# A change to a kernel

A Trainium2 kernel in Tile. Each change is traced through the code before it is run; then its result is given, and at the end why.

## The inputs

From the reference program:

~~~python
D_MODEL = 1024
BATCH = 1
SEQ = 512
DEPTH = 1
CTX_LEN = 256
GRID_W = 64
EPS = 1e-6
N_MOD = 9
D_FF = 2816
GLA_HEADS = 4
GLA_DK = D_MODEL // 8
GLA_DV = D_MODEL // 4
GLA_RANK = 16
GLA_TAU = 16.0
GLA_CHUNK = 64
DIFF_HEADS = 8
DIFF_DH = D_MODEL // 16
Q_BLOCK = 128
ROPE_BASE = 10000.0
GLA_QK = GLA_HEADS * GLA_DK
GLA_V = GLA_HEADS * GLA_DV
DIFF_QK = DIFF_HEADS * 2 * DIFF_DH
DIFF_V = DIFF_HEADS * 2 * DIFF_DH
IN_SPLITS = (GLA_QK, GLA_QK, GLA_V, GLA_V, 2 * GLA_RANK, DIFF_QK, DIFF_QK, DIFF_V, 2 * D_MODEL)
IN_COLS = 2 * GLA_QK + 2 * GLA_V + 2 * GLA_RANK + 2 * DIFF_QK + DIFF_V + 2 * D_MODEL
kernel_name = 'hybrid_gla_diffattn_macaron_dit'
_drawn_inputs = setup_inputs
def setup_inputs(seed: int = 0) -> dict:
    key = jax.random.key(seed)
    ks = jax.random.split(key, 30)
    f32 = jnp.float32
    def nrm(k, shape, scale):
        return jax.random.normal(k, shape, f32) * scale
    def gain(k, shape):
        return 1.0 + 0.02 * jax.random.normal(k, shape, f32)
    L = DEPTH
    return {
        'x': nrm(ks[0], (BATCH, SEQ, D_MODEL), 1.0),
        'c': nrm(ks[1], (BATCH, D_MODEL), 1.0),
        'ctx': nrm(ks[2], (BATCH, CTX_LEN, D_MODEL), 1.0),
        'c_ctx': nrm(ks[3], (D_MODEL,), 1.0),
        'w_ada': nrm(ks[4], (L, D_MODEL, N_MOD * D_MODEL), 0.5 * D_MODEL ** -0.5),
        'b_ada': nrm(ks[5], (L, N_MOD * D_MODEL), 0.02),
        'ffn1_norm': gain(ks[6], (L, D_MODEL)),
        'ffn1_w1': nrm(ks[7], (L, D_MODEL, D_FF), D_MODEL ** -0.5),
        'ffn1_w3': nrm(ks[8], (L, D_MODEL, D_FF), D_MODEL ** -0.5),
        'ffn1_w2': nrm(ks[9], (L, D_FF, D_MODEL), D_FF ** -0.5),
        'mix_norm': gain(ks[10], (L, D_MODEL)),
        'w_in': nrm(ks[11], (L, D_MODEL, IN_COLS), D_MODEL ** -0.5),
        'gla_gate_w2': nrm(ks[12], (L, 2, GLA_RANK, GLA_QK), GLA_RANK ** -0.5),
        'gla_gate_b': nrm(ks[13], (L, 2, GLA_QK), 0.1),
        'gla_out_norm': gain(ks[14], (L, GLA_V)),
        'diff_lambda': nrm(ks[15], (L, 4, DIFF_DH), 0.1),
        'diff_out_norm': gain(ks[16], (L, DIFF_V)),
        'w_branch_gla': nrm(ks[17], (L, GLA_V, D_MODEL), GLA_V ** -0.5),
        'w_branch_diff': nrm(ks[18], (L, DIFF_V, D_MODEL), DIFF_V ** -0.5),
        'w_out': nrm(ks[19], (L, D_MODEL, D_MODEL), D_MODEL ** -0.5),
        'ffn2_norm': gain(ks[20], (L, D_MODEL)),
        'ffn2_w1': nrm(ks[21], (L, D_MODEL, D_FF), D_MODEL ** -0.5),
        'ffn2_w3': nrm(ks[22], (L, D_MODEL, D_FF), D_MODEL ** -0.5),
        'ffn2_w2': nrm(ks[23], (L, D_FF, D_MODEL), D_FF ** -0.5),
        'final_norm': gain(ks[24], (D_MODEL,)),
    }
def setup_inputs(seed=0):
    import zlib
    import numpy as np
    out = dict(_drawn_inputs(seed))
    spreads = {}
    factors = {'ffn1_norm': 8.0,
     'mix_norm': 8.0,
     'gla_gate_w2': 2.75,
     'gla_gate_b': 8.0,
     'gla_out_norm': 25.507,
     'diff_lambda': 4.778,
     'diff_out_norm': 64.0,
     'ffn2_norm': 33.562,
     'final_norm': 8.032}
    for name, (base, spread) in spreads.items():
        noise = np.random.default_rng([zlib.crc32(name.encode()), seed]).standard_normal(out[name].shape)
        drawn = base * np.exp(spread * noise) if base else spread * noise
        out[name] = jnp.asarray(drawn.astype(out[name].dtype))
    for name, factor in factors.items():
        out[name] = (out[name] * factor).astype(out[name].dtype)
    return out
~~~

## The kernel

This version passes the check below. Parts that the changes do not touch are left out, as marked.

~~~python
import math
from contextlib import ExitStack
import numpy as np
import concourse.bass as bass
import concourse.tile as tile
from concourse import mybir
from concourse.masks import make_identity
F32 = mybir.dt.float32
F32R = mybir.dt.float32r
I32 = mybir.dt.int32
U8 = mybir.dt.uint8
AF = mybir.ActivationFunctionType
ALU = mybir.AluOpType
AX = mybir.AxisListType
PSUM = bass.MemoryType.PSUM
DRAM = bass.MemoryType.DRAM
P = 128
D = 1024
KT = D // P
TL = 512
TC = 256
T = TL + TC
# ... lines 23 to 28 stand in the diff
NL = 7
CK = 128
NCK = TL // CK
CW = CK + 1
PW = NCK * CW + TC + 1
C0 = NCK * CW
WPRI = 30
RB, WB = 2, 3
NH = 5
HN = TL // 2
HF = [(0, HN), (HN, HN)]
LAM_INIT = 0.8 - 0.6 * math.exp(-0.3 * 0)
V_BADA = 0
V_FFN1 = 72
V_MIX = 80
V_FFN2 = 88
V_FIN = 96
V_GLA = 104
V_DIFF = 112
V_GB = 120
VW = 128
def layer(tc, a, out, dump=None, stop=None):
    nc = tc.nc
    V, S, G, PE, SY = nc.vector, nc.scalar, nc.gpsimd, nc.tensor, nc.sync
    es = ExitStack()
    def pool(name, bufs=1, **kw):
        return es.enter_context(tc.tile_pool(name=name, bufs=bufs, **kw))
    cst = pool("cst")
    wp = pool("wp")
    hp = pool("hp")
    ps = pool("ps", space=PSUM)
    dr = pool("dr", space=DRAM)
    def big(nm):
        return ps.tile([P, 1024], F32, tag="big", name=nm, bufs=2)
    def sm(nm):
        return ps.tile([P, 512], F32, tag="sm", name=nm, bufs=2)
    def gm(nm):
        return ps.tile([P, 512], F32, tag="gm", name=nm, bufs=2)
    uid = [0]
    def u(s):
        uid[0] += 1
        return f"{s}{uid[0]}"
    def dbg(name, ap):
        if dump is not None and name in dump:
            SY.dma_start(dump[name], ap)
    ident = cst.tile([P, P], F32, name="ident")
    make_identity(nc, ident)
    ones = cst.tile([P, P], F32, name="ones")
    V.memset(ones, 1.0)
    vec = cst.tile([P, VW], F32, name="vec")
# ... lines 79 to 88 stand in the diff
        raw = wp.tile([P, 1024], F32, tag="raw", name=u("raw"), bufs=RB)
        hi = pl.tile([P, wt], F32R, tag="whi", name=u("whi"), bufs=n)
        lo = pl.tile([P, wt], F32R, tag="wlo", name=u("wlo"), bufs=n)
        with tc.high_priority(offset=WPRI):
            SY.dma_start(raw[:, :w], src)
            S.activation(hi[:, :w], raw[:, :w], AF.Copy)
            ld = (eng or V).tensor_tensor(lo[:, :w], raw[:, :w], hi[:, :w].bitcast(F32), op=ALU.subtract)
        loaded[0] = ld.ins
        return hi, lo
    def mm3(out_, wh, wl, xh, xlo, first, last):
# ... lines 99 to 109 stand in the diff
        for i in which:
            V.tensor_tensor(mods[:, m0 * 8:m1 * 8, i], mods[:, m0 * 8:m1 * 8, i],
                            vec[:, V_BADA + m0 * 8:V_BADA + m1 * 8], op=ALU.add)
# ... lines 113 to 118 stand in the diff
        V.tensor_scalar(y.bitcast(I32), y.bitcast(I32), -1, 0x5F3759DF, op0=ALU.mult, op1=ALU.add)
        for _ in range(3):
            V.scalar_tensor_tensor(t, y, -0.5, y, op0=ALU.mult, op1=ALU.mult)
            V.tensor_tensor(t, t, v, op=ALU.mult)
            V.scalar_tensor_tensor(y, t, 1.5, y, op0=ALU.add, op1=ALU.mult)
    class Rms:
        def __init__(self, pool_, n):
            self.p, self.n, self.c = pool_, n, 0
            self.acc = pool_.tile([P, n], F32, tag="acc", name=u("acc"), bufs=2)
        def square(self):
            self.c += 1
            if self.c == 1:
                return self.acc
            self.sq = self.p.tile([P, self.n], F32, tag="sq", name=u("sq"), bufs=2)
            return self.sq
        def add(self, ap, eng=V):
            sq = self.square()
            S.activation(sq, ap, AF.Square)
# ... lines 137 to 146 stand in the diff
        def scale(self, start=None):
            nt = self.n // P
            pv = sm(u("pv"))
            with tc.issue_after(start) if start else ExitStack():
                for t in range(nt):
                    for i, q in enumerate((self.acc, self.sq)):
                        PE.matmul(pv[:, t:t + 1], q[:, t * P:(t + 1) * P], ones[:, 0:1], start=i == 0, stop=i == 1)
            v = self.p.tile([P, nt], F32, tag="rv", name=u("v"), bufs=2)
            y = self.p.tile([P, nt], F32, tag="ry", name=u("y"), bufs=2)
            V.tensor_scalar(v, pv[:, :nt], 1.0 / D, EPS, op0=ALU.mult, op1=ALU.add)
            newton(self.p, y, v, [P, nt], "nw")
            return y
        def finish(self, R, start=None, after=None):
            if not callable(R):
                R = lambda t, R=R: R[:, t * P:(t + 1) * P]
            nt = self.n // P
            y = self.scale(start)
            with tc.issue_after(after()) if after else ExitStack():
                for t in range(nt):
                    dg = self.p.tile([P, P], F32, tag="dg", name=u("dg"), bufs=3)
                    V.tensor_scalar(dg, ident, y[:, t:t + 1], None, op0=ALU.mult)
                    mm = PE.matmul(R(t), ones, dg, start=True, stop=True)
            return mm.ins
    def mod_h(pool_, x_, R, k, m, i, ai, hh, hl):
        n = x_.shape[-1]
        h = pool_.tile([P, n], F32, tag="h", name=u("h"), bufs=2)
        sh = mods[:, m * 8 + k, i:i + 1]
        V.scalar_tensor_tensor(h, x_, modA[:, ai, k:k + 1], R, op0=ALU.mult, op1=ALU.mult)
        S.activation(hh, h, AF.Identity, bias=sh)
        V.scalar_tensor_tensor(hl, h, sh, hh.bitcast(F32), op0=ALU.add, op1=ALU.subtract)
    class Parts:
        def __init__(self, lat_, ctx=None):
            self.lat, self.ctx = lat_, ctx
        def at(self, i, k, o0, n):
            if o0 < TL:
                return self.lat[i][:, k, o0:o0 + n]
            return self.ctx[:, i, k, o0 - TL:o0 - TL + n]
    def lat_parts():
        return [hp.tile([P, KT, TL], F32R, tag=t, name=u(t)) for t in ("hH", "hL")]
    def new_h():
        return Parts(lat_parts(), hp.tile([P, 2, KT, TC], F32R, tag="hC", name=u("hC")))
    def mm_k(dst, w, h, k, segs):
        wh, wl = w
        ks = slice(k * P, (k + 1) * P)
        for o0, n in segs:
            PE.matmul(dst(o0, n), wl[:, ks], h.at(0, k, o0, n), start=(k == 0), stop=False)
        for i in (1, 0):
            for o0, n in segs:
                mm = PE.matmul(dst(o0, n), wh[:, ks], h.at(i, k, o0, n), start=False,
                               stop=(k == KT - 1 and i == 0))
        return mm.ins
    class Ffn:
        def __init__(self, w13, w2, h, segs):
            self.w13, self.w2, self.h, self.segs = w13, w2, h, segs
# ... lines 201 to 221 stand in the diff
                sl = slice(o0, o0 + n)
                S.activation(s[:, sl], pts[0][:, sl], AF.Silu)
            for o0, n in parts:
                sl = slice(o0, o0 + n)
                self.mark = V.tensor_tensor(g[:, sl], s[:, sl], pts[1][:, sl], op=ALU.mult).ins
                S.activation(gh[:, sl], g[:, sl], AF.Copy)
                V.tensor_tensor(gl[:, sl], g[:, sl], gh[:, sl].bitcast(F32), op=ALU.subtract)
            self.ring[f] = (gh, gl)
        def down_w(self, f0, nf, m, eng=None, hold=None):
            off = f0 * D + m * nf * P
            return wload(self.w2[:, off:off + nf * P], nf * P, eng, hold)
        def down(self, f0, nf, m, parts, w=None):
            wh, wl = w or self.down_w(f0, nf, m)
            for x_, o0, n, gt in parts:
                pt = gm(u("dn"))
                for j in range(nf):
                    ks = slice(j * P, (j + 1) * P)
                    gh, gl = self.ring[f0 + j]
                    mm3(pt[:, :n], wh[:, ks], wl[:, ks], gh[:, o0:o0 + n], gl[:, o0:o0 + n], j == 0, j == nf - 1)
                mm = V.scalar_tensor_tensor(x_, pt[:, :n], gt, x_, op0=ALU.mult, op1=ALU.add)
            return mm.ins
        def run(self, first, parts, extra=None):
            prev = None
            for f0, nf in CHUNKS:
                for j in range(nf):
                    if f0 + j >= first:
                        self.up(f0 + j)
                    mark = self.mark
                    if j == 0 and prev is not None:
                        for m in range(KT):
                            mark = self.down(*prev, m, parts(m))
                    if extra is not None:
                        with tc.issue_after(mark):
# ... lines 255 to 277 stand in the diff
        def ada_sum(k):
# ... lines 279 to 285 stand in the diff
                mm = PE.matmul(pa[g:g + 32, :256], scT[:, kk, :], aw[:, kk, :], start=kk < 4, stop=kk >= 4,
                               tile_position=(0, g))
            ars[k] = sp_.tile([P, 256], F32, tag="ar", name=u("ar"), bufs=3)
            S.activation(ars[k], pa[:, :256], AF.Copy)
            return mm.ins
        def ada_mods(k):
            pm = sm(u("pm"))
            for q in range(2):
                PE.transpose(pm[:, q * P:(q + 1) * P], ars[k][:, q * P:(q + 1) * P], ident)
            mt = sp_.tile([P, 2, 2], F32, tag="mt", name=u("mt"), bufs=3)
            V.tensor_reduce(mt, pm[:, :256].rearrange("p (q g i) -> p q i g", q=2, g=4)[:, :, 0:2, :], axis=AX.X,
                            op=ALU.add)
            for q in range(2):
                G.tensor_scalar(mods[:, 8 * q + k, :], mt[:, q, :],
                                vec[:, V_BADA + 8 * q + k:V_BADA + 8 * q + k + 1], None, op0=ALU.add)
            G.tensor_scalar(modA[:, 0:2, k], mods[:, 8 + k, :], 1.0, vec[:, V_FFN1 + k:V_FFN1 + k + 1],
                            op0=ALU.add, op1=ALU.mult)
        def ahead():
# ... lines 304 to 349 stand in the diff
    mod_scale(3, V_MIX, 4, 1)
    mod_scale(4, V_FFN2, 7, 0)
# ... lines 352 to 371 stand in the diff
    dbg("c1", xc)
    ffn_es.close()
    if stop == "ffn1":
        n2_es.close()
        xs1.close()
        es.close()
        return
    xsp = dr.tile([P, KT, TL], F32, name="xsp")
    SY.dma_start(xsp, xl)
    mgd = dr.tile([16, P, TL], F32, name="mgd")
    def gemm_lat(blks, eng=None):
        ws = [wload(a["win"][b], eng=eng) for b in blks]
        pts = [gm(u("pl")) for _ in blks]
        for k in range(KT):
            for w, pt in zip(ws, pts):
                mm_k(lambda o0, n: pt[:, o0:o0 + n], w, hx, k, [(0, TL)])
        return pts
    def mgate(pool_, tag, j, eng=None):
        pt, = gemm_lat([49 + j], eng)
        t = pool_.tile([P, TL], F32, tag=tag, name=u("mg"), bufs=2)
        S.activation(t, pt, AF.Tanh, scale=0.5)
        SY.dma_start(mgd[j], t)
    yp_es = ExitStack()
    ydp = yp_es.enter_context(tc.tile_pool(name="ydp", bufs=1))
    yD = ydp.tile([P, DH, TL], F32, tag="y0", name="yD")
    def gemm_fm(blk):
        w = wload(a["win"][blk])
        pl = gm(u("pl"))
        pc = sm(u("pc"))
        for k in range(KT):
            mm_k(lambda o0, n: pl if o0 == 0 else pc[:, :n], w, hx, k, [(0, TL), (TL, TC)])
        return pl, pc
    def tm_items(blk, nt, consume):
        w = []
        def item(t2):
            if not w:
                w.extend(wload(a["win"][blk + i]) for i in range(2))
            pt = gm(u("ptm"))
            for t in (t2, t2 + 1):
                o_ = pt[:, (t - t2) * 256:(t - t2 + 1) * 256]
                for k in range(KT):
                    wh, wl = w[k // 4]
                    cs = slice((k % 4) * 256, (k % 4 + 1) * 256)
                    f, l = k == 0, k == KT - 1
                    th, tl = [hx.at(q, k, t * P, P) for q in range(2)]
                    PE.matmul(o_, tl, wh[:, cs], start=f, stop=False)
                    PE.matmul(o_, th, wl[:, cs], start=False, stop=False)
                    PE.matmul(o_, th, wh[:, cs], start=False, stop=l)
            consume(t2, pt)
# ... lines 421 to 423 left out
        for _ in gen:
# ... lines 425 to 429 left out
    with tc.tile_pool(name="lmp", bufs=1) as lp:
# ... lines 431 to 439 left out
    with tc.tile_pool(name="dqp", bufs=1) as dq:
# ... lines 441 to 443 left out
        def rope(src, dst, scale):
# ... lines 445 to 449 left out
            dst = t1 if dst is None else dst
# ... lines 451 to 464 left out
        def diff_k(blk):
            pl, pc = gemm_fm(blk)
# ... lines 467 to 473 left out
            for c in range(2):
                r, o_ = slice(c * 64, (c + 1) * 64), slice((1 - c) * 64, (2 - c) * 64)
# ... lines 476 to 478 left out
        def diff_items(un, st):
# ... lines 480 to 484 left out
            def fv0():
                st["v"] = tuple(dp.tile([P, 6, 256], F32R, tag=t, name=u(t), bufs=2) for t in ("vh", "vl"))
# ... lines 487 to 495 left out
        def attend(un, st):
# ... lines 497 to 529 left out
            def value(i2):
                ah, al = aT[i2]
                hh, half = i2 // 2, i2 % 2
# ... lines 533 to 551 left out
        st = {}
        for hh, pl in enumerate(gemm_lat([0, 1], G)):
# ... lines 554 to 562 left out
        dp = df_es.enter_context(tc.tile_pool(name="dfp", bufs=1))
# ... lines 564 to 566 left out
        for un in range(1, 4):
# ... lines 568 to 582 left out
        for un in range(3):
# ... lines 584 to 599 left out
    gi = gc_es.enter_context(tc.tile_pool(name="gip", bufs=1))
# ... lines 601 to 609 left out
        pt = gm(u("pb"))
# ... lines 611 to 620 left out
    lp = lr_es.enter_context(tc.tile_pool(name="lrp", bufs=1, side="right"))
# ... lines 622 to 629 left out
    pl, pc = gemm_fm(48)
# ... lines 631 to 642 left out
        R = sm(u("Rd"))
# ... lines 644 to 683 left out
        st = {}
# ... lines 685 to 705 left out
    st, its = gla_items(0)
# ... lines 707 to 725 left out
    with tc.tile_pool(name="glp", bufs=1) as gp:
        IT = 1.0 / 16.0
        def gla_core(hd, st, tail):
# ... lines 729 to 813 left out
            def outs(hf):
# ... lines 815 to 817 left out
                ss = gp.tile([P, 2], F32, tag="ss", name=u("ss"), bufs=2)
                vv = gp.tile([P, 2], F32, tag="vv", name=u("vv"), bufs=2)
                rr = gp.tile([P, 2], F32, tag="rr", name=u("rr"), bufs=2)
                for c in range(2):
                    ch = 2 * hf + c
                    o_ = op[:, c, :]
# ... lines 824 to 834 left out
            def flips(hf):
# ... lines 836 to 842 left out
                for et in range(2):
                    S.activation(yG[:, 2 * hd + et, hs], tp[:, et * 256:(et + 1) * 256], AF.Copy,
                                 scale=gG[:, 2 * hd + et:2 * hd + et + 1])
# ... lines 846 to 867 left out
        for hd in range(GH):
# ... lines 869 to 884 left out
            st = nst
# ... lines 886 to 893 left out
    xp = xs2.enter_context(tc.tile_pool(name="xp2", bufs=1, side="right"))
    xl = xp.tile([P, KT, TL], F32, name="xl2")
# ... lines 896 to 898 left out
    with tc.tile_pool(name="brp", bufs=1, side="right") as bp:
# ... lines 900 to 908 left out
    hx = Parts(lat_parts())
    w0 = hp.tile([P, 2, 2, D], F32R, tag="hC", name="w0")
# ... lines 911 to 913 left out
    def w_out(h, m):
        o0, n = HF[h]
        sl = slice(o0, o0 + n)
        w = wo[m] if m < len(wo) else wload(a["wout"][m], eng=G if h and m % 2 else None)
        pt = gm(u("po"))
        for k in range(KT):
            mm = mm_k(lambda o_, n_: pt[:, :n_], w, Parts((zh, zl)), k, [(o0, n)])
# ... lines 921 to 924 left out
    def norm3(h, start, after):
        o0, n = HF[h]
        R = sm(u("R3"))
# ... lines 928 to 931 left out
    def up_half(f, h):
        w, _, ds = up2[f]
        for k in range(KT):
            for i in range(2):
                mm = mm_k(ds[i], w[i], f2.h, k, [HF[h]])
        return mm
    for m in range(KT):
        w_out(0, m)
        if m in (4, 6):
            i = m // 2 - 2
            raw = wp.tile([P, 1024], F32, tag="raw", name=u("raw"), bufs=RB)
# ... lines 943 to 952 left out
    if stop == "mix":
        xs2.close()
        es.close()
        return
    with tc.tile_pool(name="ffn2", bufs=1) as fp:
        f2.fp = fp
# ... lines 959 to 961 left out
        f2.run(2, lambda m: [(xl[:, m, :], 0, TL, gate[:, 3, m:m + 1])])
        out_f = out[0].rearrange("(p k t) -> p k t", p=P, k=KT)
        out_t = out[1].rearrange("(t p d) -> t p d", p=P, d=D)
        held = []
        xg = hp.tile([P, KT, TL], F32, tag="hH", name="xg")
        for o0, n in HF:
            sl = slice(o0, o0 + n)
            rf = Rms(n3, n)
            for m in range(KT):
                if o0 == 0:
                    held.append(f2.down_w(*CHUNKS[-1], m, hold=(fp, KT)))
                f2.down(*CHUNKS[-1], m, [(xl[:, m, sl], o0, n, gate[:, 3, m:m + 1])], held[m])
                rf.add(xl[:, m, sl])
                S.activation(xg[:, m, sl], xl[:, m, sl], AF.Copy, scale=vec[:, V_FIN + m:V_FIN + m + 1])
            if o0:
                tok = [big(u("tok")) for _ in range(n // P)]
                def flip(ks):
                    for k in ks:
                        for t, pt in enumerate(tok):
                            mm = PE.transpose(pt[:, k * P:(k + 1) * P], xg[:, k, o0 + t * P:o0 + (t + 1) * P], ident)
                    return mm.ins
                y = rf.scale(flip(range(4)))
                flip(range(4, KT))
                for t, pt in enumerate(tok):
                    for hs in (slice(0, D // 2), slice(D // 2, D)):
                        o = fp.tile([P, D // 2], F32, tag="ft", name=u("ft"), bufs=4)
                        if t % 2 == 0:
                            V.tensor_scalar(o, pt[:, hs], y[:, t:t + 1], None, op0=ALU.mult)
                        else:
                            S.activation(o, pt[:, hs], AF.Copy, scale=y[:, t:t + 1])
                        SY.dma_start(out_t[t][:, hs], o)
                break
            R = sm(u("Rf"))
            rf.finish(R)
            for k in range(0, KT, 2):
                o = fp.tile([P, 2, n], F32, tag="fo", name=u("fo"), bufs=4)
                V.tensor_tensor(o, xg[:, k:k + 2, sl], R[:, None, :n].to_broadcast([P, 2, n]), op=ALU.mult)
                SY.dma_start(out_f[:, k:k + 2], o)
    xs2.close()
# ... lines 1001 to 1016 stand in the diff
    r["ada01"] = g["w_ada"][0][:, :2 * D].reshape(KT, P, 2, KT, P).transpose(3, 1, 0, 2, 4).reshape(KT, P, KT, 256)
    r["ada"] = g["w_ada"][0][:, 2 * D:].T.reshape(56, P, D)
    gb = g["gla_gate_b"][0].reshape(8, P).T
    r["vecs"] = np.concatenate([_cols(g["b_ada"][0]), _cols(g["ffn1_norm"][0]), _cols(g["mix_norm"][0]),
                                _cols(g["ffn2_norm"][0]), _cols(g["final_norm"]), _cols(g["gla_out_norm"][0]),
# ... lines 1022 to 1028 stand in the diff
    def tm(wc):
        return wc.reshape(2, 4, P, 256).transpose(0, 2, 1, 3).reshape(2, P, D)
    blocks = []
    for i in range(4):
        s = slice(i * 256, (i + 1) * 256)
        blocks += [_fm(dq[:, s], 2), _fm(dk[:, s], 2), tm(dv[:, s])]
    for i in range(4):
        s, s2 = slice(i * P, (i + 1) * P), slice(i * 256, (i + 1) * 256)
        blocks += [_fm(gq[:, s], 1), _fm(gk[:, s], 1), tm(gv[:, s2]), tm(gg[:, s2])]
    blocks += [_fm(np.concatenate([lr] * 4, axis=1), 1), _fm(mg, 16)]
    r["win"] = np.concatenate(blocks, axis=0)
    r["wbr"] = np.concatenate([_fm(g["w_branch_gla"][0], 8), _fm(g["w_branch_diff"][0], 8)], axis=0)
    r["wout"] = _fm(g["w_out"][0], 8)
    w2 = g["gla_gate_w2"][0]
    st = np.zeros((4, 2, 16, 2, 512), np.float32)
    for d in range(2):
        st[:, d, :, d, :] = w2[d]
    r["gw2"] = st.reshape(P, 1024)
    r["dlam"] = g["diff_lambda"].reshape(1, 256)
    t = np.arange(TL)
    inv = np.float32(10000.0) ** (-np.arange(16, dtype=np.float32) / np.float32(16))
    ang = np.stack([(t // 64).astype(np.float32)[None, :] * inv[:, None],
                    (t % 64).astype(np.float32)[None, :] * inv[:, None]])
    co, si = np.cos(ang), np.sin(ang)
    cos = np.stack([co, co], axis=1).reshape(64, TL)
    sin = np.stack([-si, si], axis=1).reshape(64, TL)
    r["rope"] = np.stack([np.tile(cos, (2, 1)), np.tile(sin, (2, 1))], axis=1)
    i = np.arange(P)
    r["msk"] = np.stack([((i[:, None] // (2 * h) == i[None, :] // (2 * h)) &
                          (i[:, None] // h != i[None, :] // h)) for h in (64, 32, 16, 8, 4, 2, 1)],
                        axis=1).astype(np.float32)
    selb = np.zeros((8, 8, P), np.float32)
    selb[np.arange(8), np.arange(8), :] = 1.0
    r["selb"] = selb
    return {k: np.ascontiguousarray(v) for k, v in r.items()}
def kernel(**inputs):
    import concourse.bacc as bacc
    from concourse.bass_utils import run_bass_kernel_spmd
    arrays = arrange(inputs)
    nc = bacc.Bacc("TRN2", target_bir_lowering=False, num_devices=1)
    aps = {k: nc.dram_tensor(k, v.shape, mybir.dt.from_np(v.dtype), kind="ExternalInput").ap()
           for k, v in arrays.items()}
    out = nc.dram_tensor("out", (2, HN * D), F32, kind="ExternalOutput").ap()
# ... lines 1072 to 1075 left out
    return np.concatenate([o[0].reshape(P, KT, HN).transpose(2, 1, 0).reshape(HN, D), o[1].reshape(HN, D)], axis=0)[None]
~~~

## The check

Each version is built for the chip and then run in the instruction-level simulator with its race detector on. The run must end, and the outputs must be finite and agree with the reference within bounds. A version can fail by a data race, a semaphore race, a deadlock, NaN or inf, wrong values, a read of memory that it has not written, or a refusal by the build. The simulator fills memory that was never written with NaN and refuses most reads of bytes that still belong to an earlier tile. Tile gives a tile its slot at its first write; tiles of one tag take their slots in the order in which the code first writes them, while other ready work may be reordered; a deadlock over slots is found when the kernel is built. The race detector takes semaphore waits and drains, with what follows from them, as order. Queue order serves between TensorE's matmuls and transposes, except in the row-tile case below; on another engine it does not order a compute instruction's write after an earlier compute instruction's read, whatever the distance. It also counts as data races, when nothing orders them, two engines on one PSUM bank and 32-partition quadrant, reads included; two matmuls from different row tiles of one tiling mode into one bank and quadrant; and two Pool instructions in which different Q7 cores both read or both write the same 16 partitions, the cores being counted from each operand's start partition. A wait on an engine's compute instruction covers its earlier compute instructions. Most reads of SBUF or PSUM bytes last written under another tensor's name are refused, padding included.

## Change 1, to the kernel above

~~~diff
--- before.py
+++ after.py
@@ -23,6 +23,8 @@
 FF = 2816
 NF = FF // P
 CHUNKS = [(0, 6), (6, 6), (12, 5), (17, 5)]
+CHUNKS1 = [(f, 2) for f in range(0, 18, 2)] + [(18, 4)]
+TH, LH, CH = T // 2, TL // 2, TC // 2
 EPS = 1e-6
 GH = 4
 DH = 8
@@ -79,10 +81,6 @@
     SY.dma_start(vec, a["vecs"])
     mods = cst.tile([P, 72, 2], F32, name="mods")
     modA = cst.tile([P, 5, KT], F32, name="modA")
-    xs1 = ExitStack()
-    xp = xs1.enter_context(tc.tile_pool(name="xp", bufs=1, side="right"))
-    xl = xp.tile([P, KT, TL], F32, name="xl")
-    xc = xp.tile([P, KT, TC], F32, name="xc")
     loaded = [None]
     def wload(src, w=1024, eng=None, hold=None):
         pl, n, wt = (*hold, w) if hold else (wp, WB, 1024)
@@ -99,11 +97,11 @@
         PE.matmul(out_, wl, xh, start=first, stop=False)
         PE.matmul(out_, wh, xlo, start=False, stop=False)
         PE.matmul(out_, wh, xh, start=False, stop=last)
-    def ada_dot(pool_, sc, j, which):
-        w = pool_.tile([P, D], F32, tag="adaw", name=u("adaw"), bufs=4)
+    def ada_dot(pool_, junk, sc, j, which):
+        w = pool_.tile([P, D], F32, tag="adaw", name=u("adaw"), bufs=2)
         SY.dma_start(w, a["ada"][j - 16])
         for i in which:
-            jk = pool_.tile([P, D], F32, tag="adaj", name=u("adaj"), bufs=2)
+            jk = junk()
             V.scalar_tensor_tensor(jk, w, 1.0, sc[:, i, :], op0=ALU.mult, op1=ALU.mult,
                                    accum_out=mods[:, j, i:i + 1])
     def ada_bias(m0, m1, which):
@@ -113,6 +111,8 @@
     def mod_scale(dst, gv, m, i):
         V.scalar_tensor_tensor(modA[:, dst, :], mods[:, m * 8:m * 8 + 8, i], 1.0,
                                vec[:, gv:gv + KT], op0=ALU.add, op1=ALU.mult)
+    def halves(ap):
+        return ap.rearrange("p (t n) -> p t n", t=2)
     def newton(pool_, y, v, shp, tag):
         t = pool_.tile(shp, F32, tag=tag + "t", name=u("nt"))
         V.tensor_scalar(y.bitcast(I32), v.bitcast(I32), 1, None, op0=ALU.logical_shift_right)
@@ -137,10 +137,10 @@
             if 1 < self.c < KT:
                 eng.tensor_tensor(self.acc, self.acc, sq, op=ALU.add)
         def add2(self, ap, ap2):
-            n = ap.shape[-1]
+            n = TL
             sq = self.square()
-            S.activation(sq[:, :n], ap, AF.Square)
-            G.tensor_tensor(sq[:, n:], ap2, ap2, op=ALU.mult)
+            S.activation(halves(sq[:, :n]), ap, AF.Square)
+            G.tensor_tensor(halves(sq[:, n:]), ap2, ap2, op=ALU.mult)
             if 1 < self.c < KT:
                 for sl in (slice(0, n), slice(n, self.n)):
                     V.tensor_tensor(self.acc[:, sl], self.acc[:, sl], sq[:, sl], op=ALU.add)
@@ -201,21 +201,18 @@
             self.tot = sum(n for _, n in segs)
             self.ring = {}
         def psum(self):
-            if self.tot > TL:
-                t = [big(u("h13")) for _ in range(2)]
-                return t, [(lambda o0, n, q=q: q[:, o0:o0 + n]) for q in t]
             t = big(u("h13"))
             v = [t[:, :TL], t[:, TL:]]
             return v, [(lambda o0, n, q=q: q[:, o0:o0 + n]) for q in v]
         def up(self, f):
             pts, ds = self.psum()
             for i in range(2):
-                w = wload(self.w13[f, i], eng=G if f == 1 and self.tot > TL else None)
+                w = wload(self.w13[f, i])
                 for k in range(KT):
                     mm_k(ds[i], w, self.h, k, self.segs)
             self.act(f, pts)
         def act(self, f, pts):
-            fp, parts = self.fp, [(0, self.tot)] if f < NF - 1 else self.segs if self.tot > TL else HF
+            fp, parts = self.fp, [(0, self.tot)] if f < NF - 1 else HF
             s, g = [fp.tile([P, self.tot], F32, tag=t, name=u(t), bufs=2) for t in ("s", "g")]
             gh, gl = [fp.tile([P, self.tot], F32R, tag=t, name=u(t), bufs=8) for t in ("gh", "gl")]
             for o0, n in parts:
@@ -255,23 +252,36 @@
                             extra(f0 + j)
                 prev = (f0, nf)
     gate = cst.tile([P, 4, KT], F32, name="gate")
-    ada_es = ExitStack()
-    adp = ada_es.enter_context(tc.tile_pool(name="adp", bufs=1, side="right"))
-    sc = adp.tile([P, 2, D], F32, name="sc")
-    hx = new_h()
-    f1 = Ffn(a["f1w13"], a["f1w2"], hx, [(0, TL), (TL, TC)])
+    xs1, th_es, xt_es = ExitStack(), ExitStack(), ExitStack()
+    thp = th_es.enter_context(tc.tile_pool(name="thp", bufs=1, side="right"))
+    xT = xt_es.enter_context(tc.tile_pool(name="xtp", bufs=1, side="right")).tile([P, KT, 2, TH], F32, name="xT")
+    QN = 4 * TH
+    homes = [hp.tile([P, KT * TL], F32R, tag=t, name=u(t)) for t in ("hH", "hL", "hC")]
+    def quads(t):
+        return [t[:, i * QN:(i + 1) * QN].rearrange("p (k n) -> p k n", k=4) for i in range(2)]
+    B = {q: quads(t) for q, t in zip((0, 2, 3), homes)}
+    B[1] = [thp.tile([P, 4, TH], F32R, tag="s", name=u("b1"), bufs=2) for _ in range(2)]
+    spare = [t[:, 2 * QN:] for t in homes]
+    xs = dr.tile([P, KT, 2, TH], F32, name="xs")
+    w13 = a["f1w13"]
+    HT = [(0, TH), (TH, TH)]
+    h1 = Parts(B)
+    h1.at = lambda i, k, o0, n: B[k // 4 * 2 + o0 // TH][i][:, k % 4, :]
+    def psum2():
+        t = [big(u("h13")) for _ in range(2)]
+        return t, [(lambda o0, n, q=q: q[:, o0 // TH * 512:o0 // TH * 512 + TH]) for q in t]
     with tc.tile_pool(name="st", bufs=1) as sp_:
         scT = sp_.tile([P, KT, 32], F32, name="scT")
         V.memset(scT, 0.0)
         SY.dma_start(scT[:, :, 0:2], a["cT"])
         for k in range(0, KT, 2):
-            SY.dma_start(xl[:, k:k + 2, :], a["x"][:, k:k + 2, :])
-            SY.dma_start(xc[:, k:k + 2, :], a["ctx"][:, k:k + 2, :])
+            SY.dma_start(xT[:, k:k + 2], a["x"][:, k:k + 2])
         S.activation(scT[:, :, 0:2], scT[:, :, 0:2], AF.Silu)
+        xlat, xctx = xT[:, :, :, :LH], xT[:, :, :, LH:]
         r1 = Rms(sp_, T)
         for k in range(KT):
-            r1.add2(xl[:, k, :], xc[:, k, :])
-        pts, ds = f1.psum()
+            r1.add2(xlat[:, k], xctx[:, k])
+        pts, ds = psum2()
         ws = []
         R = gm(u("R")), gm(u("R"))
         ars = {}
@@ -279,7 +289,7 @@
             aw = sp_.tile([P, KT, 256], F32, tag="aw", name=u("aw"), bufs=5)
             SY.dma_start(aw, a["ada01"][k])
             if k == 0:
-                ws.extend(wload(f1.w13[0, i], eng=G) for i in range(2))
+                ws.extend(wload(w13[0, i], eng=G) for i in range(2))
             pa = sm(u("pa"))
             for kk in range(KT):
                 g = 32 * (kk % 4)
@@ -304,46 +314,217 @@
             ada_sum(0)
             ada_mods(0)
             return ada_sum(1)
+        def tok(k):
+            for i, (x_, R_) in enumerate(((xlat[:, k], R[0]), (xctx[:, k], R[1][:, :TC]))):
+                V.scalar_tensor_tensor(x_, x_, modA[:, i, k:k + 1], halves(R_), op0=ALU.mult, op1=ALU.mult)
+                S.activation(x_, x_, AF.Identity, bias=mods[:, k, i:i + 1])
+            for t in range(2):
+                hh, hl = (h1.at(i, k, t * TH, TH) for i in range(2))
+                S.activation(hh, xT[:, k, t], AF.Copy)
+                V.tensor_tensor(hl, xT[:, k, t], hh.bitcast(F32), op=ALU.subtract)
         with tc.issue_after(r1.finish(lambda t: R[t // 4][:, (t % 4) * P:(t % 4 + 1) * P], after=ahead)):
             ada_mods(1)
             mark = ada_sum(2)
         for k in range(KT):
-            mod_h(sp_, xl[:, k, :], R[0], k, 0, 0, 0, *[hx.at(q, k, 0, TL) for q in range(2)])
-            mod_h(sp_, xc[:, k, :], R[1][:, :TC], k, 0, 1, 1, *[hx.at(q, k, TL, TC) for q in range(2)])
+            tok(k)
             with tc.issue_after(mark):
                 for i in range(2):
-                    mark = mm_k(ds[i], ws[i], f1.h, k, f1.segs)
+                    mark = mm_k(ds[i], ws[i], h1, k, HT)
             if k + 2 < KT:
                 with tc.issue_after(mark):
                     ada_mods(k + 2)
                     if k + 3 < KT:
                         mark = ada_sum(k + 3)
+    ffn_es, sf_es = ExitStack(), ExitStack()
+    rg = ffn_es.enter_context(tc.tile_pool(name="ring", bufs=1))
+    sf = sf_es.enter_context(tc.tile_pool(name="sf", bufs=1))
+    def act_pair(f, pts):
+        gh, gl = ring[f]
+        s, p1, p3 = sums()[:, :T].rearrange("p (t n) -> p t n", t=2), *[q.rearrange("p (t n) -> p t n", t=2)[:, :, :TH] for q in pts]
+        S.activation(s, p1, AF.Silu)
+        V.tensor_tensor(s, s, p3, op=ALU.mult)
+        S.activation(gh, s, AF.Copy)
+        V.tensor_tensor(gl, s, gh.bitcast(F32), op=ALU.subtract)
+    def sums():
+        return sf.tile([P, D], F32, tag="Y", name=u("Y"), bufs=1)
+    ring = {}
+    def new_g(f):
+        ring[f] = tuple(rg.tile([P, 2, TH], F32R, tag=t, name=u(t), bufs=4) for t in ("gh", "gl"))
+    new_g(0)
+    act_pair(0, pts)
+    new_g(1)
+    pts, ds = psum2()
+    w1s = [wload(w13[1, i], eng=G) for i in range(2)]
+    q_ = [xT[:, 4 * (q // 2):4 * (q // 2) + 4, q % 2, :] for q in range(4)]
+    Tq = [[pl.tile([P, 4, TH], F32R, tag=f"T{q}", name=u("T")) for pl in (thp, sf)] for q in range(4)]
+    def split_q(i):
+        S.activation(Tq[i][0], q_[i], AF.Copy)
+        V.tensor_tensor(Tq[i][1], q_[i], Tq[i][0].bitcast(F32), op=ALU.subtract)
+    for i in range(2):
+        for k in range(KT):
+            mark = mm_k(ds[i], w1s[i], h1, k, HT)
+    V.tensor_tensor(q_[0], q_[0], q_[1], op=ALU.subtract)
+    V.tensor_tensor(q_[1], q_[3], q_[1], op=ALU.subtract)
+    V.scalar_tensor_tensor(q_[3], q_[0], -1.0, q_[3], op0=ALU.mult, op1=ALU.subtract)
+    split_q(0)
+    V.scalar_tensor_tensor(q_[2], q_[3], -1.0, q_[2], op0=ALU.mult, op1=ALU.subtract)
+    split_q(3)
+    split_q(1)
+    split_q(2)
+    act_pair(1, pts)
+    xt_es.close()
+    ada_es = ExitStack()
+    adp = ada_es.enter_context(tc.tile_pool(name="adp", bufs=1, side="right"))
+    sr = ada_es.enter_context(tc.tile_pool(name="sr", bufs=1, side="right"))
+    sc = adp.tile([P, 2, D], F32, name="sc")
     SY.dma_start(sc[:, 0, :], a["c"].to_broadcast([P, D]))
     SY.dma_start(sc[:, 1, :], a["c_ctx"].to_broadcast([P, D]))
     S.activation(sc, sc, AF.Silu)
     pairs, ones_ = list(range(16, 40)), list(range(40, 72))
-    def more_ada(f):
-        if f < 1:
-            return
-        n2, n1 = (2, 0) if f < 5 else (1, 2)
-        for q, n, w in ((pairs, n2, (0, 1)), (ones_, n1, (0,))):
-            for j in q[:n]:
-                ada_dot(adp, sc, j, w)
-                if j == 23:
-                    ada_bias(2, 3, (0, 1))
-                    for i in range(2):
-                        V.tensor_scalar(gate[:, i, :], mods[:, 16:24, i], 0.5, None, op0=ALU.mult)
-            del q[:n]
-    ffn_es = ExitStack()
-    f1.fp = ffn_es.enter_context(tc.tile_pool(name="ffn1", bufs=1))
-    f1.act(0, pts)
-    lat_part = lambda m: (xl[:, m, :], 0, TL, gate[:, 0, m:m + 1])
-    ctx_part = lambda m: (xc[:, m, :], TL, TC, gate[:, 1, m:m + 1])
-    f1.run(1, lambda m: [lat_part(m), ctx_part(m)], more_ada)
+    def more_ada():
+        if pairs:
+            for j in pairs[:2]:
+                ada_dot(adp, sums, sc, j, (0, 1))
+                if j < 24:
+                    G.tensor_scalar(mods[:, j, :], mods[:, j, :], vec[:, V_BADA + j:V_BADA + j + 1], None,
+                                    op0=ALU.add)
+                    G.tensor_scalar(gate[:, 0:2, j - 16], mods[:, j, :], 0.5, None, op0=ALU.mult)
+            del pairs[:2]
+        else:
+            for j in ones_[:4]:
+                ada_dot(adp, sums, sc, j, (0,))
+            del ones_[:4]
+    def split_w(raw, hi, lo):
+        S.activation(hi, raw, AF.Copy)
+        V.tensor_tensor(lo, raw, hi.bitcast(F32), op=ALU.subtract)
+        return hi, lo
+    def ring_w(raw):
+        return split_w(raw, *(wp.tile([P, 1024], F32R, tag=t, name=u(t), bufs=WB) for t in ("whi", "wlo")))
+    def prep(p, i):
+        X = wp.tile([P, 1024], F32, tag="raw", name=u("raw"), bufs=RB)
+        L = sf.tile([P, 1024], F32, tag="L", name=u("L"), bufs=1)
+        A = sf.tile([P, 512], F32, tag="A", name=u("A"), bufs=1)
+        Y = sums()
+        l, r = slice(0, 512), slice(512, 1024)
+        with tc.high_priority(offset=WPRI):
+            SY.dma_start(X[:, l], w13[2 * p, i][:, l])
+            SY.dma_start(A, w13[2 * p + 1, i][:, l])
+            SY.dma_start(L[:, r], w13[2 * p + 1, i][:, r])
+            SY.dma_start(L[:, l], w13[2 * p, i][:, r])
+            V.tensor_tensor(X[:, r], A, L[:, r], op=ALU.add)
+            V.tensor_tensor(Y[:, l], X[:, l], X[:, r], op=ALU.add)
+            V.tensor_tensor(Y[:, r], X[:, l], A, op=ALU.add)
+            V.tensor_tensor(A, Y[:, l], L[:, l], op=ALU.add)
+            return ring_w(X), ring_w(Y), L, A
+    def late(w):
+        with tc.high_priority(offset=WPRI):
+            return split_w(w[2], spare[1], spare[2]), split_w(w[3], spare[0][:, :512], spare[0][:, 512:])
+    def prod(dst, w, c0, op, first):
+        for k in range(4):
+            ks = slice(c0 + k * P, c0 + (k + 1) * P)
+            hi, lo = w[0][:, ks], w[1][:, ks]
+            bh, bl = op[0][:, k, :], op[1][:, k, :]
+            PE.matmul(dst, lo, bh, start=first and k == 0, stop=False, skip_group_check=True)
+            PE.matmul(dst, hi, bl, start=False, stop=False, skip_group_check=True)
+            mm = PE.matmul(dst, hi, bh, start=False, stop=k == 3, skip_group_check=True)
+        return mm.ins
+    ss = {}
+    def small(tag):
+        return sr.tile([P, TH], F32, tag=tag, name=u(tag), bufs=1)
+    def unit(p, i, w, fills, nxt):
+        t = big(u("st"))
+        pa, pf, pe = t[:, :TH], t[:, 512:512 + TH], sm(u("pe"))[:, :TH]
+        X, Y = w[0], w[1]
+        def out(q, c, neg, add=None, psum=None):
+            f, h = 2 * p + q // 2, q % 2
+            sq = s[:, q, :]
+            if i == 0:
+                if psum is None:
+                    V.tensor_tensor(sq, c, add, op=ALU.add)
+                return S.activation(sq, sq if psum is None else psum, AF.Silu, scale=-1.0 if neg else 1.0)
+            if psum is None:
+                V.tensor_tensor(c, c, add, op=ALU.add)
+            src = c if psum is None else psum
+            if neg:
+                V.scalar_tensor_tensor(sq, src, -1.0, sq, op0=ALU.mult, op1=ALU.mult)
+            else:
+                V.tensor_tensor(sq, sq, src, op=ALU.mult)
+            gh, gl = (g[:, h, :] for g in ring[f])
+            S.activation(gh, sq, AF.Copy)
+            V.tensor_tensor(gl, sq, gh.bitcast(F32), op=ALU.subtract)
+        if i == 0:
+            s = ss[p] = thp.tile([P, 4, TH], F32, tag="s", name=u("s"), bufs=2)
+            new_g(2 * p)
+            new_g(2 * p + 1)
+        s = ss[p]
+        L, S4 = late(w)
+        prod(pa, X, 0, B[0], True)
+        c1 = small("c1")
+        S.activation(c1, pa, AF.Copy)
+        prod(pf, X, 512, Tq[0], True)
+        prod(pa, Y, 0, Tq[3], False)
+        c2 = small("c2")
+        S.activation(c2, pa, AF.Copy)
+        for f in fills[:len(fills) // 2]:
+            f()
+        if not fills:
+            prod(pe, L, 0, B[2], True)
+            out(0, c1, False, pe)
+        prod(pa, Y, 512, Tq[1], False)
+        c3 = small("c3")
+        S.activation(c3, pa, AF.Copy)
+        for f in fills[len(fills) // 2:]:
+            f()
+        nw = prep(*nxt) if nxt else None
+        out(3, c3, True, pf)
+        more_ada()
+        prod(pa, L, 512, Tq[2], False)
+        out(2, None, True, psum=pa)
+        if fills:
+            prod(pe, L, 0, B[2], True)
+            out(0, c1, False, pe)
+        prod(pf, S4, 0, B[3], False)
+        out(1, c2, False, pf)
+        return nw
+    w2d = a["f1w2"]
+    def down_w(f0, nf, m, eng=None, hold=None):
+        off = f0 * D + m * nf * P
+        return wload(w2d[:, off:off + nf * P], nf * P, eng, hold)
+    LAT, CTX = (slice(0, LH), TL), (slice(LH, TH), TC)
+    def down(f0, nf, w, c0, seg):
+        (sl, n), (wh, wl) = seg, w
+        pt = gm(u("dn"))
+        o_ = halves(pt[:, :n])
+        for j in range(nf):
+            ks = slice(c0 + j * P, c0 + (j + 1) * P)
+            gh, gl = (g[:, :, sl] for g in ring[f0 + j])
+            mm3(o_, wh[:, ks], wl[:, ks], gh, gl, j == 0, j == nf - 1)
+        return o_
+    def down_add(p, m, wd):
+        if m % 4 == 0:
+            wd[0] = wload(w2d[:, 2 * p * D + m * 256:2 * p * D + (m + 4) * 256])
+        y = sr.tile([P, 2, TH], F32, tag="yd", name=u("yd"), bufs=2)
+        for i, seg in enumerate((LAT, CTX)):
+            S.activation(y[:, :, seg[0]], down(2 * p, 2, wd[0], m % 4 * 256, seg), AF.Copy, scale=gate[:, i, m:m + 1])
+        G.dma_start(xs[:, m], y, accum_op=ALU.add)
+    units = [(p, i) for p in range(1, NF // 2) for i in range(2)]
+    w = prep(*units[0])
+    SY.dma_start(xs, a["x"])
+    wd = [None]
+    downs = [(p, m) for p in range(NF // 2 - 2) for m in range(KT)]
+    for n, un in enumerate(units):
+        if n in (1, 2):
+            more_ada()
+        fills = [lambda d=d: down_add(*d, wd) for d in downs[:(0, 4, 8)[min(n, 2)] if n < 3 else 4]]
+        del downs[:len(fills)]
+        w = unit(*un, w, fills, units[n + 1] if n + 1 < len(units) else None)
+    assert not downs
     assert not pairs and not ones_
     ada_bias(3, 5, (0, 1))
     ada_bias(5, 9, (0,))
     ada_es.close()
+    sf_es.close()
+    th_es.close()
     V.tensor_scalar(gate[:, 2, :], mods[:, 40:48, 0], 0.5, None, op0=ALU.mult)
     V.tensor_scalar(gate[:, 3, :], mods[:, 64:72, 0], 0.5, None, op0=ALU.mult)
     mod_scale(2, V_MIX, 4, 0)
@@ -352,20 +533,32 @@
     if dump is not None and "mods" in dump:
         V.memset(mods[:, 40:, 1], 0.0)
     dbg("mods", mods)
+    xp = xs1.enter_context(tc.tile_pool(name="xp", bufs=1, side="right"))
+    xl = xp.tile([P, KT, TL], F32, name="xl")
+    xc = xp.tile([P, KT, TC], F32, name="xc")
     n2_es = ExitStack()
     n2 = n2_es.enter_context(tc.tile_pool(name="n2", bufs=1, side="right"))
     rl, rc = Rms(n2, TL), Rms(n2, TC)
     dnw, held = ffn_es.enter_context(tc.tile_pool(name="dnw", bufs=1)), []
+    with tc.high_priority(offset=WPRI):
+        for m in range(KT):
+            SY.dma_start(halves(xl[:, m, :]), xs[:, m, :, :LH])
+        for m in range(KT):
+            SY.dma_start(halves(xc[:, m, :]), xs[:, m, :, LH:])
+    def down_last(w, seg, x_, gt):
+        o_ = down(*CHUNKS1[-1], w, 0, seg)
+        V.scalar_tensor_tensor(halves(x_), o_, gt, halves(x_), op0=ALU.mult, op1=ALU.add)
     for m in range(KT):
-        w = f1.down_w(*CHUNKS[-1], m, hold=(dnw, NH) if m < NH else None)
-        f1.down(*CHUNKS[-1], m, [lat_part(m)], w)
+        w = down_w(*CHUNKS1[-1], m, hold=(dnw, NH) if m < NH else None)
+        down_last(w, LAT, xl[:, m, :], gate[:, 0, m:m + 1])
         held += [w] * (m < NH)
         rl.add(xl[:, m, :])
     R2 = big(u("R"))
     rl.finish(R2)
     hx = new_h()
     for m in range(KT):
-        f1.down(*CHUNKS[-1], m, [ctx_part(m)], held[m] if m < NH else f1.down_w(*CHUNKS[-1], m, G))
+        w = held[m] if m < NH else down_w(*CHUNKS1[-1], m, G)
+        down_last(w, CTX, xc[:, m, :], gate[:, 1, m:m + 1])
         rc.add(xc[:, m, :], G)
         mod_h(n2, xl[:, m, :], R2[:, :TL], m, 3, 0, 2, *[hx.at(q, m, 0, TL) for q in range(2)])
     dbg("x1", xl)
@@ -1001,16 +1194,16 @@
     es.close()
 def _fm(w, n):
     return w.reshape(KT, P, n, P).transpose(2, 1, 0, 3).reshape(n, P, D)
-def _w2(w):
+def _w2(w, chunks):
     b = w.reshape(NF, P, KT, P)
-    return np.concatenate([b[f0:f0 + nf].transpose(1, 2, 0, 3).reshape(P, -1) for f0, nf in CHUNKS], axis=1)
+    return np.concatenate([b[f0:f0 + nf].transpose(1, 2, 0, 3).reshape(P, -1) for f0, nf in chunks], axis=1)
 def _cols(v):
     return v.reshape(-1, P).T
 def arrange(inp):
     g = {k: np.asarray(v) for k, v in inp.items()}
     r = {}
-    r["x"] = g["x"][0].T.reshape(KT, P, TL).transpose(1, 0, 2)
-    r["ctx"] = g["ctx"][0].T.reshape(KT, P, TC).transpose(1, 0, 2)
+    x, ctx = (v.T.reshape(KT, P, 2, -1).transpose(1, 0, 2, 3) for v in (g["x"][0], g["ctx"][0]))
+    r["x"] = np.concatenate([x, ctx], axis=3)
     r["c"] = g["c"].reshape(1, D)
     r["c_ctx"] = g["c_ctx"].reshape(1, D)
     r["cT"] = np.stack([g["c"][0].reshape(KT, P).T, g["c_ctx"].reshape(KT, P).T], axis=2)
@@ -1022,7 +1215,7 @@
                                 _cols(g["diff_out_norm"][0]), gb], axis=1)
     for n in "12":
         r[f"f{n}w13"] = np.stack([_fm(g[f"ffn{n}_w1"][0], NF), _fm(g[f"ffn{n}_w3"][0], NF)], axis=1)
-        r[f"f{n}w2"] = _w2(g[f"ffn{n}_w2"][0])
+        r[f"f{n}w2"] = _w2(g[f"ffn{n}_w2"][0], CHUNKS1 if n == "1" else CHUNKS)
     w = g["w_in"][0]
     gq, gk, gv, gg, lr, dq, dk, dv, mg = np.split(
         w, np.cumsum([512, 512, 1024, 1024, 32, 1024, 1024, 1024]).tolist(), axis=1)
~~~

### Trace

**Step 1. Inventory, in diff order.**
- Constants: `CHUNKS1` (nine pairs plus `(18, 4)`), `TH=384`, `LH=256`, `CH=128`.
- `xl`, `xc` leave the start. `ada_dot` takes `junk`, and `adaw` drops to 2 slots.
- `halves` is new, and `add2` uses it.
- `Ffn.psum/up/act` lose their wide branches.
- New pools `thp`, `xtp` (right), `ring`, `sf` (left), `adp`, `sr` (right). `homes` take tags hH/hL/hC, each with two quads and a `spare`. DRAM tile `xs`.
- `tok`, `act_pair`, the operand sums, `prep`, `late`, `prod`, `unit`, `down_add`, and the unit loop.
- Reload of `xl`/`xc` from `xs`, then `down_last`.
- Host: `_w2(w, chunks)`, and `x` and `ctx` merged into one array.

**Step 2. Host layout.** `x.T` reshaped `(KT,P,2,256)` joins ctx `(KT,P,2,128)` on axis 3, giving `[P,8,2,384]`, the shape of `xT` and `xs`. `w2` for a pair gives `[P,8,2,128]`, so offset `2*p*D + m*256` is right, with `m % 4 * 256` inside a load of 1024. The last chunk starts at `18*D + m*512`. These agree.

**Step 3. Are the first two blocks right?** `QN=1536`, so two quads use 3072 of 4096 elements and `spare` has 1024. `h1.at` picks `B[k//4*2 + o0//TH][i][:, k%4, :]`: k=5, o0=384 gives B[3], row 1. `tok` writes every k and both halves before `mm_k` for that k. R from `finish` has columns in token order, since `add2` writes `sq[:, :512]` through `halves`; `halves(R_)` is [P,2,256] or [P,2,128], matching `x_`. Only R is a PSUM input there. `psum2` puts the halves at columns 0 and 512, separate banks, so each `start` clears its own bank. `act_pair` views `[:, :, :TH]` and reads no unwritten column.

**Step 4. Is the algebra right?** Call the weight blocks A11 (`X[:,l]`), A12 (`L[:,l]`), A21 (`A`), A22 (`L[:,r]`).
- `X[:,r]`=A21+A22; `Y[:,l]`=A11+A21+A22; `Y[:,r]`=A11+A21; A becomes the sum of all four.
- Operands: q0=B11−B12; q1=B22−B12; q3=−q0−q3=B12−B11−B22; q2=−q3−q2=B11+B22−B12−B21.

`q_[1]` is formed from the old `q_[3]`, and each split follows its final write.
- c1=A11·B11. C11=c1+A12·B21, as `pe` gives.
- c2=c1+Y_l·q3. C12=c2+X_r·q0+S4·B22. B11 terms: A11−(A11+A21+A22)+(A21+A22)=0. B12 terms: A11+A21+A22−A21−A22=A11. B22 terms: −(A11+A21+A22)+all=A12. Correct.
- c3=c2+Y_r·q1. B12: (A11+A21+A22)−(A11+A21)=A22. B22: −A22. B11: −A21−A22.
- C22: c3+pf gives B12: A22−A21−A22=−A21 and B22: −A22, with B11 cancelled. That is −C22, and `neg` is True.
- C21: c3+A22·q2 gives −A21·B11−A22·B21, again negated by `neg`.

For i==0 the sign goes into `scale=-1.0` before Silu; for i==1 into the −1.0 multiplier. All four signs hold.

**Step 5. Do the PSUM groups survive mid-group reads?** `pa` is bank 0 and `pf` bank 1 of a `big`; `pe` is its own `sm`. Only the first product of each has `start` (`first and k == 0`); later ones accumulate on set bits. The Trainium skill's PSUM page allows a synchronised read of a partial sum, and says `last_mm` changes nothing. The reader and TensorE share a bank at c1, c2, c3; these are tracked tile accesses, so semaphores order them. No other group starts in these banks.

**Step 6. Weight slots.** whi/wlo have three. Unit n holds X, Y; a `down_add` with m%4==0 takes the third. n=2 has eight fills, so a second load comes at m=4, in the second half of the fills, after X's and Y's last products. `prep(nxt)` then needs two, and X, Y and the first load have no later use. L and A have one slot each: `late(w)` reads them at the head of the unit, before `prep(nxt)` writes. `spare` is rewritten only after the previous unit's L and S4 products. `Y` has one slot shared with `junk`, whose users need only DMA, V, S, never a later Y. No cycle.

**Step 7. Ring slots (four).** ring[0],[1] come from the direct blocks. Pair p is written at n=2p−1.
- n=0: no fills. n=1: (0,0..3), then ring[2],[3] written.
- n=2: (0,4..7),(1,0..3). n=3: (1,4..7), then ring[4],[5] take freed slots of 0,1.
- Middle, n=9: pair 5 is written after (4,4..7); the reused slots are pair 3's, finished at n=7.
- n=17: pair 9 is written, with fills (8,4..7). n=18, 19: no fills; pair 10 takes pair 8's.

Fills total 4+8+15·4=72=9·8, so `assert not downs` holds. The last chunk finds 18 to 21 present. Tag "s": B[1][0], B[1][1], then s for p=1, 2; B[1] is last read by f=1.

**Step 8. Modulation timing.** Is `gate` written before `down_add` reads it? n=0 does 16,17; the extra call at n=1 does 18,19, before m=0..3. n=1 and the extra call at n=2 do 20 to 23, before m=4..7. Calls total 22; 12 for pairs and 8 for singles suffice. Biases: 16 to 23 in `more_ada`, 24 to 39 and 40 to 71 afterwards; none twice.

**Step 9. DRAM accumulation.** `G.dma_start(xs[:, m], y, accum_op=ALU.add)` is issued from GpSimd, where the DMA page places accumulation, without cast. That page warns that an accumulate beside another access of the same bytes loses data. Here `xs` is a tracked tile: the initial copy, repeated adds to one m and the final reads overlap by address, so each waits for completion. `y` is written whole by the two segments ([2,256] and [2,128]).

**Step 10. Space, in bytes.** Base: homes 49152, wp 32768, printed cst 2400, sum 84320. During the units: ring 24576, sf 34816 (Y 4096, L 4096, A 2048, T 24576), thp 36864, adp 16384, sr 10752. Total 207712 against about 212,800, leaving about 5,100. During `st`: 84320+36864+24576+59136=204896. Constants in omitted lines could add; none is visible. Pools close last-in-first-out on each side: sr, adp, then thp on the right; sf before dnw on the left.

**Step 11. Tail.** `xl` and `xc` are read from all of `xs[:, m]`, then `down_last` adds f=18..21 with matching `halves`. `new_h` follows the last home reads. `Ffn` now serves `f2` only, width 512, where the removed branches were dead. Operands of `V.tensor_tensor(sq, c, add)` include a single PSUM input.

**Step 12. Forecast.** No fault follows from the printed lines. The riskiest access is the accumulating DMA on `xs`; it closes through `xs = dr.tile(...)`, a tile whose overlapping accesses are ordered. The residual doubts are the margin of about 5,100 bytes and rounding in the block sums, small with the hi/lo splits. The version is expected to pass.

Verdict before the run: it passes the check (chance of passing: 82 in 100).

### Result

The version passed the check. It also gave the right result on a Trainium2 chip.

## Why change 1 passed

A near version read memory that it had not written, or went out of bounds:

~~~text
RuntimeError: Attempt to read data for sbuf tensor gate_80 (id: 11) accessed memory that's uninitialized
~~~

From that version to this one:

~~~diff
--- before.py
+++ after.py
@@ -466,5 +466,5 @@
         c2 = small("c2")
         S.activation(c2, pa, AF.Copy)
-        for f in fills[:2]:
+        for f in fills[:len(fills) // 2]:
             f()
         if not fills:
@@ -474,5 +474,5 @@
         c3 = small("c3")
         S.activation(c3, pa, AF.Copy)
-        for f in fills[2:]:
+        for f in fills[len(fills) // 2:]:
             f()
         nw = prep(*nxt) if nxt else None
@@ -484,5 +484,5 @@
             prod(pe, L, 0, B[2], True)
             out(0, c1, False, pe)
-        prod(pf, S4, 0, B[3], True)
+        prod(pf, S4, 0, B[3], False)
         out(1, c2, False, pf)
         return nw
@@ -512,7 +512,12 @@
     SY.dma_start(xs, a["x"])
     wd = [None]
-    for n, (p, i) in enumerate(units):
-        fills = [lambda m=4 * i + j: down_add(p - 1, m, wd) for j in range(4)] if p < NF // 2 - 1 else []
-        w = unit(p, i, w, fills, units[n + 1] if n + 1 < len(units) else None)
+    downs = [(p, m) for p in range(NF // 2 - 2) for m in range(KT)]
+    for n, un in enumerate(units):
+        if n in (1, 2):
+            more_ada()
+        fills = [lambda d=d: down_add(*d, wd) for d in downs[:(0, 4, 8)[min(n, 2)] if n < 3 else 4]]
+        del downs[:len(fills)]
+        w = unit(*un, w, fills, units[n + 1] if n + 1 < len(units) else None)
+    assert not downs
     assert not pairs and not ones_
     ada_bias(3, 5, (0, 1))
~~~

The place most easily broken is the first reads of `gate`. `down_add` scales by `gate[:, i, m:m + 1]`, and column j−16 is written only when `more_ada` handles j = 16 to 23, two columns a call. Inside `unit`, both halves of `fills` run before its `more_ada()`.

In the near version `units[0]` is (1, 0), so its fills are `down_add(0, m)` for m = 0 to 3, and `fills[:2]` runs before any `more_ada` call. Column 0 is read before anything writes it. The message names `gate_80` as uninitialized; that it is column 0 is likely.

The passing loop gives n=0 no fills. The call in unit 0 writes columns 0 and 1, and `if n in (1, 2):` adds a call before units 1 and 2. So columns 0 to 3 exist before (0, 0..3) at n=1, and 4 to 7 before (0, 4..7) at n=2. The rule comes from the message and the code: a column must be written before the first instruction that reads it.

The change of `prod(pf, S4, 0, B[3], True)` to `False` keeps the `X` term in `pf`; by the PSUM page, a start there would overwrite it. That error alone was not run.

The trace in hindsight. Step 8 decided it: it asked whether `gate` precedes `down_add` and counted columns 0 to 3 before n=1's fills and 4 to 7 before n=2's. Step 5 covers the start flag on `pf`.

False: step 6, "a second load comes at m=4, in the second half of the fills". At n=2 the fills are (0, 4..7), then (1, 0..3): the first load is at m=4 in the first half, the second at m=0 of pair 1. Its slot conclusion stands. Step 6 also says the users of `Y` "need only DMA, V, S": `act_pair` fills a `sums()` tile from matmul results, and `ring_w(Y)` needs a whi slot that earlier matmuls free; these matmuls come earlier in the code, so "No cycle" stands. Step 1 lists `adp` among "New pools"; it existed and was moved.

Step 11's "width 512" for `f2` rests on left-out lines. The pass settles that the space sufficed and the rounding stayed within bounds.

To carry over. When deferred work is interleaved with a loop that also produces its scale factors in pieces, tabulate, for the first trips, which columns exist before each consumer is issued.
